# A change to a kernel

A Trainium2 kernel in Tile. Each change is traced through the code before it is run; then its result is given, and at the end why.

## The inputs

From the reference program:

~~~python
D_MODEL = 1024
BATCH = 1
SEQ = 512
DEPTH = 1
MLA_HEADS = D_MODEL // 128
QK_NOPE_DIM = 64
QK_ROPE_DIM = 32
V_HEAD_DIM = 64
Q_LORA_RANK = 3 * D_MODEL // 8
KV_LORA_RANK = D_MODEL // 4
MLA_WIDTH = MLA_HEADS * V_HEAD_DIM
CONV_CHANNELS = D_MODEL - MLA_WIDTH
CONV_WIDTH = 31
ROPE_THETA = 10000.0
Q_BLOCK = 128
N_EXPERTS = 16
CAPACITY_FACTOR = 2
D_FF_EXPERT = 2 * D_MODEL
IN_COLS = Q_LORA_RANK + KV_LORA_RANK + QK_ROPE_DIM + 2 * CONV_CHANNELS
DEEPNORM_ALPHA = (2.0 * DEPTH) ** 0.25
DEEPNORM_BETA = (8.0 * DEPTH) ** -0.25
LN_EPS = 1e-5
RMS_EPS = 1e-6
kernel_name = "hybrid_mla_conformer_ecmoe_deepnorm"
_drawn_inputs = setup_inputs
def setup_inputs(seed: int = 0) -> dict:
    key = jax.random.key(seed)
    ks = jax.random.split(key, 24)
    f32 = jnp.float32
    L = DEPTH
    def nrm(k, shape, scale):
        return jax.random.normal(k, shape, f32) * scale
    def gain(k, shape):
        return 1.0 + 0.02 * jax.random.normal(k, shape, f32)
    x = jax.random.normal(ks[0], (BATCH, SEQ, D_MODEL), f32)
    offsets = jax.random.randint(ks[1], (BATCH, 1), 0, 64, dtype=jnp.int32)
    positions = jnp.arange(SEQ, dtype=jnp.int32)[None, :] + offsets
    return {
        "x": x,
        "positions": positions,
        "emb_ln_g": gain(ks[2], (D_MODEL,)),
        "emb_ln_b": nrm(ks[3], (D_MODEL,), 0.02),
        "w_in": nrm(ks[4], (L, D_MODEL, IN_COLS), D_MODEL ** -0.5),
        "q_norm_g": gain(ks[5], (L, Q_LORA_RANK)),
        "w_qb": nrm(ks[6], (L, Q_LORA_RANK, MLA_HEADS * (QK_NOPE_DIM + QK_ROPE_DIM)), Q_LORA_RANK ** -0.5),
        "kv_norm_g": gain(ks[7], (L, KV_LORA_RANK)),
        "w_kvb": nrm(ks[8], (L, KV_LORA_RANK, MLA_HEADS * (QK_NOPE_DIM + V_HEAD_DIM)), KV_LORA_RANK ** -0.5),
        "conv_w": nrm(ks[9], (L, CONV_WIDTH, CONV_CHANNELS), CONV_WIDTH ** -0.5),
        "conv_b": nrm(ks[10], (L, CONV_CHANNELS), 0.02),
        "conv_ln_g": gain(ks[11], (L, CONV_CHANNELS)),
        "conv_ln_b": nrm(ks[12], (L, CONV_CHANNELS), 0.02),
        "w_o": nrm(ks[13], (L, MLA_WIDTH + CONV_CHANNELS, D_MODEL), D_MODEL ** -0.5 * DEEPNORM_BETA),
        "ln1_g": gain(ks[14], (L, D_MODEL)),
        "ln1_b": nrm(ks[15], (L, D_MODEL), 0.02),
        "w_router": nrm(ks[16], (L, D_MODEL, N_EXPERTS), D_MODEL ** -0.5),
        "w_gate": nrm(ks[17], (L, N_EXPERTS, D_MODEL, D_FF_EXPERT), D_MODEL ** -0.5),
        "w_up": nrm(ks[18], (L, N_EXPERTS, D_MODEL, D_FF_EXPERT), D_MODEL ** -0.5),
        "w_down": nrm(ks[19], (L, N_EXPERTS, D_FF_EXPERT, D_MODEL), D_FF_EXPERT ** -0.5 * DEEPNORM_BETA),
        "ln2_g": gain(ks[20], (L, D_MODEL)),
        "ln2_b": nrm(ks[21], (L, D_MODEL), 0.02),
    }
def setup_inputs(seed=0):
    import zlib
    import numpy as np
    out = dict(_drawn_inputs(seed))
    spreads = {}
    factors = {'q_norm_g': 8.0,
     'kv_norm_g': 8.0,
     'conv_b': 5.998,
     'conv_ln_g': 8.0,
     'conv_ln_b': 22.964,
     'ln1_g': 2.67,
     'ln1_b': 2.792,
     'ln2_g': 8.75,
     'ln2_b': 8.124}
    for name, (base, spread) in spreads.items():
        noise = np.random.default_rng([zlib.crc32(name.encode()), seed]).standard_normal(out[name].shape)
        drawn = base * np.exp(spread * noise) if base else spread * noise
        out[name] = __import__('jax').numpy.asarray(drawn.astype(out[name].dtype))
    for name, factor in factors.items():
        out[name] = (out[name] * factor).astype(out[name].dtype)
    return out
~~~

## The kernel

This version passes the check below. Parts that the changes do not touch are left out, as marked.

~~~python
from contextlib import ExitStack, contextmanager
import concourse.bass as bass
import concourse.tile as tile
from concourse import mybir
from concourse._compat import with_exitstack
F32 = mybir.dt.float32
F32R = mybir.dt.float32r
BF16 = mybir.dt.bfloat16
I32 = mybir.dt.int32
AF = mybir.ActivationFunctionType
OP = mybir.AluOpType
AX = mybir.AxisListType
D, S, TT, DC = 1024, 512, 4, 8
HEADS, NOPE, ROPE, VD = 8, 64, 32, 64
QR, KVR, CC, CW = 384, 256, 512, 31
E, CAP, FF = 16, 64, 2048
ALPHA = 2.0 ** 0.25
LN_EPS, RMS_EPS = 1e-5, 1e-6
QK_SCALE = (NOPE + ROPE) ** -0.5
MAGIC = 12582912.0
INV_2PI = 0.15915494309189535
PI_LO = 3.1415925
PREFETCH, LATE = 22, 14
IDLE = 4, 4, 7, 7, 4
TAIL = 2
RANK_AT = 0, 4
ORDER = (0, 0), (1, 0), (2, 0), (3, 0), (0, 1), (1, 1), (2, 1), (3, 1)
TAPS = ((0, 0), (0, 0), (4, 0), (4, 0))
WIN_GROUPS = (("a01", 672, 256), ("g01", 1184, 256), ("q1", 256, 256), ("q2", 512, 160), ("q0", 0, 256),
              ("a23", 928, 256), ("g23", 1440, 256))
def two_pi_parts():
    import numpy as np
    rest, parts = 2 * np.pi, []
    for bits in (8, 8, 8):
        e = int(np.floor(np.log2(rest)))
        q = 2.0 ** (e - bits + 1)
        p = float(np.floor(rest / q) * q)
        parts.append(p)
        rest -= p
    parts.append(float(np.float32(rest)))
    return parts
@with_exitstack
def layer_kernel(ctx, tc, x, positions, emb_ln_g, emb_ln_b, w_in, q_norm_g, w_qb, kv_norm_g, w_kvb,
# ... lines 44 to 46 left out
    slots = ctx.enter_context(tc.tile_pool(name="slots", bufs=1))
    keep = ctx.enter_context(tc.tile_pool(name="keep", bufs=1))
    low = [0]
    @contextmanager
    def filler(after=0):
        saved = tc.cur_priority
        low[0] = max(low[0], 100000 + after)
        tc.cur_priority = low[0]
        yield
        low[0] = tc.cur_priority
        tc.cur_priority = saved
    def slot(i, dt=F32):
        return slots.tile([128, 2048], dt, name=f"s{i}")
    def quarters(t):
        return [t[:, j * 512:(j + 1) * 512] for j in range(4)]
    def bcast(v, n):
        return bass.AP(tensor=v.tensor, offset=v.offset, ap=[[0, 128], [1, n]])
    def rows(v, n):
        return bass.AP(tensor=v.tensor, offset=v.offset, ap=[[128, n], [1, 128]])
# ... lines 66 to 68 left out
    def take_slot():
        i = n_taken[0]
        n_taken[0] += 1
        if i < len(first_ring):
            return slot(first_ring[i])
        return slot(ring[(i - len(first_ring)) % len(ring)])
    def quarter_tile(q):
        return slots.tile([128, S], F32, name=f"q{q}")
    def pair_tile(dt=F32R):
        return slots.tile([128, 2, S], dt, name="sq", bufs=2)
# ... lines 79 to 109 left out
    ident = keep.tile([128, 128], F32, name="ident")
    nc.vector.tensor_scalar(ident, jp, 0.0, None, op0=OP.is_equal)
    before = keep.tile([128, 128], BF16, name="before")
    nc.vector.tensor_scalar(before, jp, 0.0, None, op0=OP.is_gt)
    halves = keep.tile([128, 128], F32, name="halves")
# ... lines 115 to 120 left out
    ag = keep.tile([128, TT, 2], F32, name="ag")
    nc.vector.tensor_copy(ag[:, :, 1], tok_i)
    second = keep.tile([128, 1], F32, name="second")
    nc.vector.tensor_scalar(second, ag[:, 0, 1:2], 64.0, None, op0=OP.is_ge)
    idx = keep.tile([128, 1], I32, name="idx")
    ones_b = keep.tile([128, 128], BF16, name="ones_b")
    nc.vector.memset(ones_b, 1.0)
    nc.gpsimd.iota(iota_i, pattern=[[1, CAP]], base=0, channel_multiplier=0)
    iota = keep.tile([128, CAP], F32, name="iota")
    nc.vector.tensor_copy(iota, iota_i)
    gb = keep.tile([128, 4 * DC], F32, name="gb")
    half_n = keep.tile([128, 1], F32, name="half_n")
    nc.vector.memset(half_n, -0.5)
    h1 = keep.tile([128, TT, D], F32, name="h1")
    aff = keep.tile([128, TT, E], F32, name="aff")
    pos = keep.tile([128, TT, E], F32, name="pos")
    first_ring = [14, 8, 9, 11, 17, 6, 15, 16, 12, 13, 0, 1, 18, 7, 10, 2, 3, 4, 5, 19]
    ring = [r for r in first_ring if r < 18]
    def rstd_of(mv):
        nc.gpsimd.tensor_scalar(mv[:, 2:3], mv[:, 1:2], LN_EPS, None, op0=OP.add)
        nc.gpsimd.tensor_tensor(mv[:, 2:3], mv[:, 2:3], half_n, op=OP.pow)
        nc.vector.scalar_tensor_tensor(mv[:, 3:4], mv[:, 0:1], -1.0, mv[:, 2:3], op0=OP.mult, op1=OP.mult)
    def split(hi, lo, src, eng):
        nc.scalar.activation(hi, src, AF.Identity)
        eng.tensor_tensor(lo, src, hi.bitcast(F32), op=OP.subtract)
    ordered = set()
    def tensor(ins):
        if nc.tensor in ordered:
            tc.keep_in_program_order(ins)
    def vector(ins):
        if nc.vector in ordered:
            tc.keep_in_program_order(ins)
    lost = keep.tile([128, 2, TT, TT + 1], F32, name="lost")
    nc.vector.memset(lost, 0.0)
    nc.vector.tensor_scalar(lost[:, :, :, TT], ag[:, None, :, 1].to_broadcast([128, 2, TT]), 1.0 - S, None, op0=OP.add)
    def compare(e, t, here, mask):
        tensor(nc.tensor.transpose(here, aff[:, t, e:e + 1].to_broadcast([128, 128]), ident))
        for u in range(t + 1):
            vector(nc.vector.scalar_tensor_tensor(mask[:, u], here, aff[:, u, e:e + 1], ones_b if u < t else before,
                                                  op0=OP.is_le, op1=OP.mult, accum_out=lost[:, e % 2, u, t:t + 1]))
    def count(t, sums, mask):
        for u in range(t + 1):
            tensor(nc.tensor.matmul(sums[:, t:t + 1], mask[:, u], ones_b[:, :1], start=u == 0, stop=u == t))
    def rank(e, sums):
        both = keep.tile([128, TT], F32, name="both", bufs=2)
        nc.vector.reduce_sum(both, lost[:, e % 2], axis=AX.X)
        nc.vector.tensor_tensor(pos[:, :, e], sums, both, op=OP.subtract)
    def mask_tile(pool):
        return pool.tile([128, TT, 128], BF16, name="mask", bufs=4)
    def mm3(p, a, b, start, stop, **kw):
        tensor(nc.tensor.matmul(p, a[0], b[0], start=start, stop=False, **kw))
        tensor(nc.tensor.matmul(p, a[0], b[1], start=False, stop=False, **kw))
        tensor(nc.tensor.matmul(p, a[1], b[0], start=False, stop=stop, **kw))
    with ExitStack() as pre:
        tp = pre.enter_context(tc.tile_pool(name="pre", bufs=1))
        ps = pre.enter_context(tc.tile_pool(name="pre_ps", bufs=1, space=bass.MemoryType.PSUM))
        def bank(kind="pj"):
            return ps.tile([128, 512], F32, name=kind, bufs={"pj": 3, "tr": 2, "st": 1, "cn": 1, "cv": 1}[kind])
        n_tmp = [0]
        def tmp():
            n_tmp[0] += 1
            return quarter_tile(n_tmp[0] % 4)
        lat = quarters(slot(18))
        s19 = slot(19)
        G, V = nc.gpsimd, nc.vector
        xv = [h1[:, t, :] for t in range(TT)]
        for t in range(TT):
            nc.sync.dma_start(xv[t], x[0, t * 128:(t + 1) * 128, :])
        vrows = [tp.tile([n, 128], F32, name=f"vrow{i}") for i, n in enumerate((16, 17))]
        row_of = lambda r: (0, r) if r < 16 else (1, r - 16) if r < 33 else (2, r - 33)
        col = {}
        def load_rows(vectors):
            r0 = sum(n for n, _ in col.values())
            for name, v, n in vectors:
                i, r = row_of(r0)
                nc.scalar.dma_start(vrows[i][r:r + n, :], rows(v, n))
                col[name] = (n, r0)
                r0 += n
        raws = {}
        win_slots = [(6, 7), (8, 9), (10, 11), (12, 13)]
        def load_win(g):
            name, c0, n = WIN_GROUPS[g]
            raw = slot(14 + g % 2)[:, :8 * n].rearrange("p (c n) -> p c n", c=8)
            src = w_in[0, :, c0:c0 + n].rearrange("(c p) n -> p c n", p=128)
            raws[g] = raw
            return [lambda a=a: nc.sync.dma_start(raw[:, 4 * a:4 * a + 4], src[:, 4 * a:4 * a + 4]) for a in range(2)]
        win = {}
        def split_win(g, engines):
            name, c0, n = WIN_GROUPS[g]
            raw = raws.pop(g)
            hi, lo = (slot(i, F32R).rearrange("p (c n) -> p c n", c=8) for i in win_slots[g % 4])
            for j in range(2):
                win[c0 + 128 * j] = (hi, lo, 128 * j)
                for a in range(2):
                    eng = engines[2 * j + a]
                    cs, ns = slice(4 * a, 4 * a + 4), slice(128 * j, 128 * j + 128)
                    if name == "q2" and j:
                        for c in range(4 * a, 4 * a + 4):
                            kb = raw[:, c, None, 128:160].to_broadcast([128, 4, ROPE])
                            h4, l4 = (z[:, c, 128:].rearrange("p (r n) -> p r n", r=4) for z in (hi, lo))
                            nc.scalar.activation(h4, kb, AF.Identity)
                            eng.tensor_tensor(l4, kb, h4.bitcast(F32), op=OP.subtract)
                    else:
                        split(hi[:, cs, ns], lo[:, cs, ns], raw[:, cs, ns], eng)
                    yield
# ... lines 226 to 231 left out
        vcol = tp.tile([128, 65], F32, name="vcol")
        def to_columns(a, b):
            pv = bank("cn")
            nc.tensor.transpose(pv[:, :b - a], vrows[row_of(a)[0]], ident[:b - a, :b - a])
            nc.vector.tensor_copy(vcol[:, a:b], pv[:, :b - a])
        to_columns(0, 16)
        def vc(name, i):
            return vcol[:, col[name][1] + i:col[name][1] + i + 1]
        ones_f = tmp()[:, :128]
        nc.vector.memset(ones_f, 1.0)
        zeros = tp.tile([32, 1], F32, name="zeros")
        nc.vector.memset(zeros, 0.0)
        ones_r = tp.tile([128, 128], F32R, name="ones_r")
        nc.vector.tensor_copy(ones_r, ones_f)
        for t in range(TT):
            st = tp.tile([128, 2, 6], F32, name="st", bufs=2)
            for a in range(2):
                nc.vector.bn_stats(st[:, a, :], xv[t][:, a * 512:(a + 1) * 512])
            mv = tp.tile([128, 4], F32, name="mve", bufs=4)
            nc.vector.bn_aggr(mv[:, 0:2], st)
            rstd_of(mv)
            if t % 2:
                nc.vector.tensor_scalar(xv[t], xv[t], mv[:, 2:3], mv[:, 3:4], op0=OP.mult, op1=OP.add)
            else:
                nc.scalar.activation(xv[t], xv[t], AF.Identity, scale=mv[:, 2:3], bias=mv[:, 3:4])
        hhi = quarters(slot(2, F32R)) + quarters(slot(3, F32R))
        hlo = quarters(slot(4, F32R)) + quarters(slot(5, F32R))
        hT = list(zip(hhi, hlo))
        sp0, sp1 = split_win(0, [V, G, G, G]), split_win(1, [V, G, G, G])
        for sp in (sp0, sp1, sp0, sp1):
            next(sp)
        for c in range(DC):
            p = bank("tr")
            for t in range(TT):
                nc.tensor.transpose(p[:, t * 128:(t + 1) * 128], xv[t][:, c * 128:(c + 1) * 128], ident)
            nc.scalar.activation(hhi[c], p, AF.Identity, scale=vc("eg", c), bias=vc("eb", c))
            hf = tmp()
            nc.vector.tensor_scalar(hf, p, vc("eg", c), vc("eb", c), op0=OP.mult, op1=OP.add)
            nc.vector.tensor_tensor(hlo[c], hf, hhi[c].bitcast(F32), op=OP.subtract)
        for sp in (sp0, sp1, sp0, sp1):
            next(sp, None)
        def project(c0, kind="pj"):
            p = bank(kind)
            hi, lo, j = win[c0]
            for c in range(DC):
                mm3(p, (hi[:, c, j:j + 128], lo[:, c, j:j + 128]), hT[c], c == 0, c == DC - 1)
            return p
        load_rows((("qg", q_norm_g, 3), ("kg", kv_norm_g, 2), ("cb", conv_b, 4), ("cg", conv_ln_g, 4),
                   ("cbb", conv_ln_b, 4)))
        cwrow = tmp()[:CW]
        nc.scalar.dma_start(cwrow, conv_w[0])
        rr = tp.tile([128, 2], F32, name="rr")
# ... lines 284 to 287 left out
        pw = bank("cn")
        cw = tp.tile([128, 4, CW], F32, name="cw")
# ... lines 290 to 292 left out
        HP = S + CW - 1
        hp = [s19[:, j * HP:(j + 1) * HP] if j < 3 else tp.tile([128, HP], F32, name="hp") for j in range(4)]
        cva = quarters(slot(16))
# ... lines 296 to 298 left out
        def glu(j, n_act, n_pe):
            pa = project(QR + KVR + ROPE + j * 128)
            pg = project(QR + KVR + ROPE + CC + j * 128)
            sg = tmp()
            nc.scalar.activation(sg, pg, AF.Tanh, scale=0.5)
            nc.vector.scalar_tensor_tensor(hp[j][:, CW // 2:CW // 2 + S], sg, 1.0, pa, op0=OP.add, op1=OP.mult)
            src = [hp[j][:, k:k + S] for k in range(CW)]
            w = [cw[:, j, k:k + 1] for k in range(CW)]
            part = bank("cv")
            for k in range(n_act):
                if k:
                    pt = tmp()
                    nc.scalar.activation(pt, src[k], AF.Identity, scale=w[k])
                    nc.gpsimd.tensor_tensor(cva[j], cva[j], pt, op=OP.add)
                else:
                    nc.scalar.activation(cva[j], src[k], AF.Identity, scale=w[k], bias=vc("cb", j))
            with filler():
                for i in range(n_pe):
                    k = n_act + i
                    if i % 4 == 0:
                        dg = tmp()
                    d = dg[:, i % 4 * 128:(i % 4 + 1) * 128]
                    nc.gpsimd.tensor_tensor(d, ident, w[k].to_broadcast([128, 128]), op=OP.mult)
                    nc.tensor.matmul(part, d, src[k], start=i == 0, stop=i == n_pe - 1)
                last = CW - 1
                for k in range(n_act + n_pe, CW):
                    if k == 0:
                        nc.vector.tensor_scalar(part, src[k], w[k], vc("cb", j), op0=OP.mult, op1=OP.add)
                    else:
                        nc.vector.scalar_tensor_tensor(part if k < last or n_pe else cva[j], src[k], w[k],
                                                       cva[j] if k == n_act and not n_pe else part,
                                                       op0=OP.mult, op1=OP.add)
                if n_pe and n_act:
                    nc.vector.tensor_tensor(cva[j], part, cva[j], op=OP.add)
                elif n_pe:
                    nc.scalar.activation(cva[j], part, AF.Identity, bias=vc("cb", j))
        sinS, cosT = lat[2:]
        def rope_tables():
# ... lines 337 to 340 left out
            kk = tmp()
            nc.vector.tensor_scalar(kk, ang, INV_2PI, MAGIC, op0=OP.mult, op1=OP.add)
            nc.vector.tensor_scalar(kk, kk, MAGIC, None, op0=OP.subtract)
            for part in two_pi_parts():
                nc.vector.scalar_tensor_tensor(ang, kk, -part, ang, op0=OP.mult, op1=OP.add)
            nc.vector.tensor_scalar(ang, ang, PI_LO, -PI_LO, op0=OP.min, op1=OP.max)
            nc.scalar.activation(sinS, ang, AF.Sin, scale=rr[:, 1:2])
            nc.scalar.activation(cosT, ang, AF.Sin, scale=0.5)
            nc.vector.tensor_tensor(cosT, cosT, cosT, op=OP.mult)
            nc.vector.tensor_scalar(cosT, cosT, -2.0, 1.0, op0=OP.mult, op1=OP.add)
        def squares(p):
            sf = tmp()
            nc.scalar.activation(sf, p, AF.Square)
            sq = pair_tile()
            split(sq[:, 0], sq[:, 1], sf, nc.gpsimd)
            return sq
        def add_up(pst, sq, start, stop):
            nc.tensor.matmul(pst, ones_r, sq[:, 0], start=start, stop=False)
            nc.tensor.matmul(pst, ones_r, sq[:, 1], start=False, stop=stop)
        def root(p, scale, eps, rs):
            m = tmp()
            nc.vector.tensor_tensor(m.rearrange("p (t n) -> p t n", t=TT), p.rearrange("p (t n) -> p t n", t=TT),
                                    ident[:, None, :].to_broadcast([128, TT, 128]), op=OP.mult)
            nc.vector.reduce_sum(rs, m.rearrange("p (t n) -> p t n", t=TT), axis=AX.X)
            nc.gpsimd.tensor_scalar(rs, rs, scale, eps, op0=OP.mult, op1=OP.add)
            nc.gpsimd.tensor_tensor(rs, rs, half_n.to_broadcast([128, TT]), op=OP.pow)
        def root_row(p, scale, eps):
            rs = tp.tile([128, TT], F32, name="rs", bufs=2)
            root(p, scale, eps, rs)
            r = bank("cn")
            for t in range(TT):
                nc.tensor.transpose(r[:, t * 128:(t + 1) * 128], rs[:, t:t + 1].to_broadcast([128, 128]), ident)
            return r
        shuf = [(i + 16) % 32 for i in range(32)]
        def rope(p, dst):
            raw = tmp()
            nc.scalar.activation(raw, p, AF.Identity)
            sh = tmp()
            nc.vector.stream_shuffle(sh, raw, shuf)
            nc.gpsimd.tensor_tensor(raw, raw, cosT, op=OP.mult)
            nc.vector.tensor_tensor(sh, sh, sinS, op=OP.mult)
            nc.vector.tensor_tensor(sh, raw, sh, op=OP.add)
            split(dst[0], dst[1], sh, nc.gpsimd)
        def load(g):
            for ld in load_win(g):
                ld()
        def run(*gens):
            for g in gens:
                for _ in g:
                    pass
        GG = [G] * 4
        load(2)
        load(3)
        glu(0, *TAPS[0])
        rope_tables()
        run(split_win(2, GG))
        load(4)
        glu(1, *TAPS[1])
        run(split_win(3, GG))
        load(5)
        s0, s1, s17 = slot(0, F32R), slot(1, F32R), slot(17, F32R)
        cqn = list(zip(quarters(s0)[:3], quarters(s1)[:3]))
        ckvn = list(zip((quarters(s0)[3], quarters(s1)[3]), quarters(s17)[:2]))
        kraw = lat[:2]
        sqs = []
        pst = bank("st")
        for j in range(2):
            p = project(QR + j * 128)
            nc.scalar.activation(kraw[j], p, AF.Identity)
            sqs.append(squares(p))
            run(split_win(4, GG)) if j else None
        load(6)
        pk = project(QR + KVR)
        add_up(pst, sqs[0], True, False)
        add_up(pst, sqs[1], False, True)
        kpe = (quarters(s17)[3], tp.tile([128, S], F32R, name="kpe_lo"))
        rope(pk, kpe)
        run(split_win(5, GG))
        wq_raw = []
        for b in range(2):
            t = slot(15 - b)[:, :1152].rearrange("p (c n) -> p c n", c=3)
            nc.sync.dma_start(t, w_qb[0, :, b * 384:(b + 1) * 384].rearrange("(c p) n -> p c n", p=128))
            wq_raw.append(t)
        qsq = []
        pq = None
        for j in range(3):
            p = project(j * 128)
            if j == 0:
                r = root_row(pst, 1.0 / KVR, RMS_EPS)
                for i, (hi, lo) in enumerate(ckvn):
                    nc.vector.scalar_tensor_tensor(kraw[i], kraw[i], vc("kg", i), r, op0=OP.mult, op1=OP.mult)
                    split(hi, lo, kraw[i], nc.gpsimd)
                pq = bank("st")
            else:
                add_up(pq, qsq[j - 1], j == 1, False)
            nc.scalar.activation(cqn[j][0], p, AF.Identity, scale=vc("qg", j))
            nc.vector.scalar_tensor_tensor(cqn[j][1], p, vc("qg", j), cqn[j][0].bitcast(F32), op0=OP.mult, op1=OP.subtract)
            qsq.append(squares(p))
        run(split_win(6, GG))
        wkvb = slot(15).rearrange("p (c n) -> p c n", c=2)
        nc.sync.dma_start(wkvb, w_kvb[0].rearrange("(c p) n -> p c n", p=128))
        glu(2, *TAPS[2])
        add_up(pq, qsq[2], False, True)
        rq = tp.tile([128, TT], F32, name="rq")
        root(pq, 1.0 / (QR * QK_SCALE ** 2), RMS_EPS / QK_SCALE ** 2, rq)
        s12, s13 = slot(12, F32R), slot(13, F32R)
        wqn = list(zip(quarters(s12)[:3], quarters(s13)[:3]))
        wqr = [quarters(s12)[3], quarters(s13)[3], quarters(s17)[2]]
        for b in range(2):
            w4 = wq_raw[b].rearrange("p c (h f) -> p c h f", h=4)
            for c in range(3):
                hi, lo = (z[:, b * 256:(b + 1) * 256].rearrange("p (h f) -> p h f", h=4) for z in wqn[c])
                split(hi, lo, w4[:, c, :, :NOPE], nc.gpsimd)
                hi, lo = (wqr[c][:, k * 256 + b * 128:k * 256 + (b + 1) * 128].rearrange("p (h f) -> p h f", h=4)
# ... lines 455 to 463 left out
        def rotary(g):
            p = bank("cn")
            for c in range(3):
                w = tuple(wqr[c][:, k * 256 + g * 128:k * 256 + (g + 1) * 128] for k in range(2))
                mm3(p, w, cqn[c], c == 0, c == 2)
            qr[g] = pair_tile()
            rope(p, (qr[g][:, 0], qr[g][:, 1]))
# ... lines 471 to 477 left out
        zero = tp.tile([128, 1], F32, name="zero")
        nc.vector.memset(zero, 0.0)
        def copy_to(k, dst, src, r0):
            if k:
                nc.gpsimd.tensor_tensor(dst, src, zero[r0:r0 + dst.shape[0]].to_broadcast(dst.shape), op=OP.add)
            else:
                nc.scalar.activation(dst, src, AF.Identity)
        for qe, ke, qo, ko in qk:
            for k in range(2):
                copy_to(k, ke[k][64:96], kpe[k][64:96].bitcast(F32), 64)
                copy_to(k, ko[k][0:64], kpe[k][0:64].bitcast(F32), 0)
                copy_to(0, qo[k][0:32], zeros.to_broadcast([32, S]), 0)
        def heads(i, w, n, src, even, odd, kind):
            p = bank(kind)
            for c in range(n):
                mm3(p, tuple(z[:, i * 128:(i + 1) * 128] for z in w[c]), src[c], c == 0, c == n - 1)
            split(even[0][0:64], even[1][0:64], p[0:64], nc.vector)
            split(odd[0][64:128], odd[1][64:128], p[64:128], nc.vector)
        def keys(i, kind="cn"):
            qe, ke, qo, ko = qk[i % 2]
            heads(i, wkn, 2, ckvn, ke, ko, kind)
        def queries(i, kind="cn"):
            qe, ke, qo, ko = qk[i % 2]
            heads(i, wqn, 3, cqn, qe, qo, kind)
            for n, dst in ((2 * (i % 2), [z[64:96] for z in qe]), (2 * (i % 2) + 1, [z[32:64] for z in qo])):
                for k in range(2):
                    copy_to(k, dst[k], qr[i // 2][32 * n:32 * n + 32, k, :].bitcast(F32), 32 * n)
# ... lines 505 to 513 left out
        def load_wo(half, q, r):
            t = slot(r)
            if half == 0:
                nc.sync.dma_start(t.rearrange("p (c n) -> p c n", c=2),
                                  w_o[0, q * 256:q * 256 + 256, :].rearrange("(c p) n -> p c n", p=128))
            else:
                nc.sync.dma_start(t.rearrange("p (c n) -> p c n", c=4),
                                  w_o[0, 512:, q * 512:q * 512 + 512].rearrange("(c p) n -> p c n", p=128))
            return t.rearrange("p (c n) -> p c n", c=2)
        def split_wo(half, q, raw, pair, engines):
            hi, lo = (slot(i, F32R).rearrange("p (c n) -> p c n", c=2) for i in pair)
            for c in range(2):
                for a in range(2):
                    cs = slice(a * 512, (a + 1) * 512)
                    split(hi[:, c, cs], lo[:, c, cs], raw[:, c, cs], engines[2 * c + a])
            for c in range(2):
                for n in range(2):
                    i = (2 * q + c, n) if half == 0 else (4 + 2 * c + n, q)
                    wo[i] = tuple(z[:, c, n * 512:(n + 1) * 512] for z in (hi, lo))
        vrows.append(tp.tile([32, 128], F32, name="vrow0"))
        load_rows((("g1", ln1_g, 8), ("b1", ln1_b, 8), ("g2", ln2_g, 8), ("b2", ln2_b, 8)))
        to_columns(33, 65)
        nc.vector.tensor_copy(gb, vcol[:, 33:65])
        wr = tp.tile([128, DC, E], F32, name="wr")
        nc.scalar.dma_start(wr, w_router[0].rearrange("(c p) n -> p c n", p=128))
        pw = bank("cn")
        for c in range(DC):
            nc.tensor.matmul(pw[:, :E], gb[:, DC + c:DC + c + 1].to_broadcast([128, 128]), wr[:, c, :],
                             start=c == 0, stop=c == DC - 1)
        wr_b = tp.tile([128, E], F32, name="wr_b")
        nc.vector.tensor_copy(wr_b, pw[:, :E])
        nc.vector.tensor_tensor(wr, wr, gb[:, :DC, None].to_broadcast([128, DC, E]), op=OP.mult)
        ones_f = tmp()[:, :128]
        nc.vector.memset(ones_f, 1.0)
        pw = bank("cn")
        for c in range(DC):
            nc.tensor.matmul(pw[:, :E], ones_f, wr[:, c, :], start=c == 0, stop=c == DC - 1)
        nc.vector.scalar_tensor_tensor(wr, pw[:, None, :E].to_broadcast([128, DC, E]), -1.0 / D, wr,
                                       op0=OP.mult, op1=OP.add)
        emb_gb = [[sinS, cosT], lat[:2]]
        for a, v in enumerate((emb_ln_g, emb_ln_b)):
            for half in range(2):
                nc.sync.dma_start(emb_gb[a][half], bcast(v[half * 512:(half + 1) * 512], 512))
        def residual(t, half):
            cs = slice(half * 512, (half + 1) * 512)
            for a, op in enumerate((OP.mult, OP.add)):
                tc.keep_in_program_order(
                    nc.gpsimd.tensor_tensor(xv[t][:, cs], xv[t][:, cs], emb_gb[a][half], op=op))
        grp = list(zip(quarters(slot(7, F32R)), quarters(slot(10, F32R))))
        rinv = tp.tile([128, TT, HEADS], F32, name="rinv")
        pT, po, sc = {}, {}, {}
        pr_ring = quarters(slot(11))
        def scores(i, t):
# ... lines 567 to 572 left out
            for s in range(2):
                h = 2 * i + s
                m = tp.tile([128, 1], F32, name="mx", bufs=4)
# ... lines 576 to 581 left out
        def transpose_p(i, t):
            if t % 2 == 0:
                pT[i, t // 2] = slot(8 + t // 2).rearrange("p (s a n) -> p s a n", s=2, a=4)
            for s in range(2):
                pr = sc[i, t][s]
                pt = bank("tr")
                for k in range(TT):
                    nc.tensor.transpose(pt[:, k * 128:(k + 1) * 128], pr[:, k * 128:(k + 1) * 128], ident)
                dst = pT[i, t // 2][:, s, :, (t % 2) * 128:(t % 2 + 1) * 128]
                src = pt.rearrange("p (a n) -> p a n", a=4)
                nc.scalar.activation(dst, src, AF.Identity)
            nc.vector.reciprocal(rinv[:, t, 2 * i:2 * i + 2], rinv[:, t, 2 * i:2 * i + 2])
        def p_v(i, a):
            if a == 0:
                po[i] = bank("st")
            for k in range(TT):
                for s in range(2):
                    h = 2 * i + s
                    nc.tensor.matmul(po[i][s * 64:(s + 1) * 64, a * 256:(a + 1) * 256], vt[k][:, h * VD:(h + 1) * VD],
                                     pT[i, a][:, s, k, :], start=k == 0, stop=k == TT - 1)
        def finish(i):
            pr_b = bank("tr")
            for t in range(TT):
                for s in range(2):
                    h = 2 * i + s
                    nc.tensor.matmul(pr_b[s * 64:(s + 1) * 64, t * 128:(t + 1) * 128],
                                     rinv[:, t, h:h + 1].to_broadcast([128, 64]), ident, start=True, stop=True)
            rb = tmp()
            nc.scalar.activation(rb, pr_b, AF.Identity)
            of = tmp()
            nc.vector.tensor_tensor(of, po[i], rb, op=OP.mult)
            split(grp[i][0], grp[i][1], of, nc.gpsimd)
        def channel_sum(src):
            p = bank("cn")
            sqs = []
            for j in range(4):
                sq = pair_tile()
                split(sq[:, 0], sq[:, 1], src(j), nc.gpsimd)
                add_up(p, sq, j == 0, j == 3)
            return p
        def conv_mean():
            return channel_sum(lambda j: cva[j])
        def conv_norm(pm):
            def centred(j):
                nc.vector.scalar_tensor_tensor(cva[j], pm, -1.0 / CC, cva[j], op0=OP.mult, op1=OP.add)
                sq = lat[j % 2]
                nc.scalar.activation(sq, cva[j], AF.Square)
                return sq
            return channel_sum(centred)
        def conv_out(pvv):
            cr = root_row(pvv, 1.0 / CC, LN_EPS)
            cg_hi = quarters(slot(19, F32R))
            cg_lo = [z[:, a] for z in (pair_tile(), pair_tile()) for a in range(2)]
            for j in range(4):
                nc.vector.tensor_tensor(cva[j], cva[j], cr, op=OP.mult)
                sf = lat[j % 2]
                nc.scalar.activation(sf, cva[j], AF.Silu, scale=vc("cg", j), bias=vc("cbb", j))
                split(cg_hi[j], cg_lo[j], sf, nc.gpsimd)
                grp.append((cg_hi[j], cg_lo[j]))
        def at(n):
            if n == 9:
                raws["A"] = load_wo(0, 0, 6), load_wo(0, 1, 15)
            if n == 11:
                split_wo(0, 0, raws["A"][0], (12, 13), [G] * 4)
            if n == 13:
                split_wo(0, 1, raws["A"][1], (0, 1), [G] * 4)
                raws["B"] = load_wo(1, 0, 6), load_wo(1, 1, 15)
            if 1 <= n < 9:
                residual((n - 1) // 2, (n - 1) % 2)
# ... lines 651 to 670 left out
        st1 = [tp.tile([128, 2, 6], F32, name="st1", bufs=4) for _ in range(TT)]
# ... lines 672 to 684 left out
        def take(steps, n=5):
            for _ in range(n):
                next(steps, None)
# ... lines 688 to 690 left out
        pm = conv_mean()
# ... lines 692 to 701 left out
        def turn(t, q):
            seg = xv[t][:, q * 512:(q + 1) * 512]
            p = bank("tr")
            for c in range(4):
                tensor(nc.tensor.transpose(p[:, c * 128:(c + 1) * 128], seg[:, c * 128:(c + 1) * 128], ident))
            hTt[t, q] = tmp()
            nc.scalar.activation(hTt[t, q], p, AF.Identity)
        def moments(t):
            mvs[t] = mv = tp.tile([128, 4], F32, name="mv1", bufs=4)
            nc.vector.bn_aggr(mv[:, 0:2], st1[t])
            rstd_of(mv)
        sums, firsts = bank("cn"), [bank("cv"), bank("st")]
        def first_counts(e):
            return firsts[e][:, 256:256 + TT]
        def logits(t, q):
            return sums[:, (2 * t + q) * E:(2 * t + q + 1) * E]
        def route(t, q):
            for c in range(4 * q, 4 * q + 4):
                tensor(nc.tensor.matmul(logits(t, q), hTt[t, q][:, (c % 4) * 128:(c % 4 + 1) * 128], wr[:, c, :],
                                        start=c % 4 == 0, stop=c % 4 == 3))
        def affinity(t):
            lg = tp.tile([128, 2, E], F32, name="lg", bufs=2)
# ... lines 724 to 727 left out
            sm = tp.tile([128, 4], F32, name="sm", bufs=2)
            vector(nc.vector.reduce_max(sm[:, 0:1], lg, axis=AX.X, negate=True))
            ex = tp.tile([128, E], F32, name="ex", bufs=2)
# ... lines 731 to 734 left out
        def normalise(t):
            tc.keep_in_program_order(
                nc.scalar.activation(xv[t], xv[t], AF.Identity, scale=mvs[t][:, 2:3], bias=mvs[t][:, 3:4]))
        masks = {}
        def begin_ranks(t, e):
            masks[t, e] = mask_tile(tp)
            compare(e, t, firsts[e][:, t % 2 * 128:(t % 2 + 1) * 128], masks[t, e])
        def end_ranks(t):
            for e in range(2):
                count(t, first_counts(e), masks.pop((t, e)))
        def idle(i):
            p = bank()
            for _ in range(IDLE[i]):
                tensor(nc.tensor.matmul(p[:, :128], ident, ident, start=True, stop=True))
# ... lines 749 to 797 left out
    wk = ctx.enter_context(tc.tile_pool(name="work", bufs=2))
    ps = ctx.enter_context(tc.tile_pool(name="moe_ps", bufs=1, space=bass.MemoryType.PSUM))
    def spread(dst, c0, scale):
        for q in range(2):
            p = ps.tile([128, 512], F32, name="sg", bufs=2)
            for c in range(4):
                cc = c0 + 4 * q + c
                nc.tensor.transpose(p[:, c * 128:(c + 1) * 128], gb[:, cc:cc + 1].to_broadcast([128, 128]), ident)
            nc.scalar.activation(dst[:, q * 512:(q + 1) * 512], p, AF.Identity, scale=scale)
    def start_acc():
        tiles = [slot(18), slot(19)]
        gb_t = take_slot()
        gb_l = [gb_t[:, a * D:(a + 1) * D] for a in range(2)]
        for a in range(2):
            spread(gb_l[a], a * DC, ALPHA)
        for t in range(TT):
            acc.append(tiles[t // 2][:, t % 2 * D:(t % 2 + 1) * D])
            for a, op in enumerate((OP.mult, OP.add)):
                eng = nc.gpsimd if t == 0 else nc.vector
                eng.tensor_tensor(acc[t], acc[t] if a else h1[:, t, :], gb_l[a], op=op)
    def gather(pair):
        oh = wk.tile([128, TT, 2 * CAP], F32, name="oh", bufs=1)
        xg = wk.tile([128, DC, 2 * CAP], F32, name="xg", bufs=1)
# ... lines 821 to 825 left out
        for c0 in range(0, DC, width):
            p = ps.tile([128, 512], F32, name="sg", bufs=2)
# ... lines 828 to 836 left out
        for s in range(1 if pair == E // 2 - 1 else 2):
            gate = wk.tile([128, TT, 2, CAP], F32, name="gate", bufs=1)
            ab = aff[:, :, 2 * pair + s, None, None].to_broadcast([128, TT, 2, CAP])
            nc.gpsimd.tensor_tensor(gate, oh4[:, :, s, None, :].to_broadcast([128, TT, 2, CAP]), ab, op=OP.mult)
            p = ps.tile([128, 512], F32, name="sg", bufs=2)
# ... lines 842 to 846 left out
    def scatter(y, g, e):
        for t in range(TT):
            pp = []
            for hf in range(2):
                p = ps.tile([128, 512], F32, name="sg", bufs=2)
                nc.tensor.matmul(p, g[hf * 64:(hf + 1) * 64, t * 128:(t + 1) * 128], y[hf * 64:(hf + 1) * 64, :],
                                 start=True, stop=True)
                pp.append(p)
            for hf in range(2):
                a = acc[t][:, hf * 512:(hf + 1) * 512]
                nc.vector.tensor_tensor(a, pp[hf], a, op=OP.add)
    def last_rows():
        nc.vector.tensor_copy(ag[:, :, 0], aff[:, :, E - 1])
        p = ps.tile([128, 512], F32, name="sg", bufs=2)
        for hf in range(2):
            for t in range(TT):
                nc.tensor.matmul(p[hf * 64:(hf + 1) * 64, :2], hot[E // 2 - 1][:, t, CAP:], ag[:, t],
                                 start=t == 0, stop=t == TT - 1)
        gi = wk.tile([128, 2], F32, name="gi", bufs=1)
        nc.vector.tensor_copy(gi, p[:, :2])
        nc.vector.scalar_tensor_tensor(idx, gi[:, 1:2], 2.0, second, op0=OP.mult, op1=OP.add)
        return gi[:, 0:1]
    def norm_rows():
        for t in range(TT):
# ... lines 871 to 873 left out
            mv = wk.tile([128, 4], F32, name="mv2", bufs=4)
# ... lines 875 to 888 left out
    for e in range(E):
# ... lines 890 to 894 left out
        for k in range(2):
            p = ps.tile([128, 2, 512], F32, name=f"gu{k}")
            for c in range(DC):
                if e == 0 and k == 0:
                    xg = next(nxt)
                if c == RANK_AT[1] and k == RANK_AT[0] and e + 2 < E:
                    pr = ps.tile([128, 512], F32, name="tr")
# ... lines 902 to 928 left out
        py = ps.tile([128, 512], F32, name="py")
# ... lines 930 to 942 left out
        for b in range(2):
            p = ps.tile([128, 512], F32, name="tr")
# ... lines 945 to 950 left out
        if last:
# ... lines 952 to 960 left out
            st2 = [wk.tile([128, 2, 6], F32, name="st2", bufs=4) for _ in range(TT)]
            norm_rows()
            eps2 = keep.tile([128, 1], F32, name="eps2")
            nc.vector.memset(eps2, LN_EPS)
            warm = keep.tile([128, 1], F32, name="warm")
# ... lines 966 to 983 left out
    mv = wk.tile([128, 5], F32, name="mvr", bufs=1)
    nc.vector.bn_aggr(mv[:, 0:2], st2[0][:, 0, :])
    pm = ps.tile([128, 512], F32, name="tr")
# ... lines 987 to 998 left out
_INS = ["x", "positions", "emb_ln_g", "emb_ln_b", "w_in", "q_norm_g", "w_qb", "kv_norm_g", "w_kvb",
        "conv_w", "conv_b", "conv_ln_g", "conv_ln_b", "w_o", "ln1_g", "ln1_b", "w_router",
        "w_gate", "w_up", "w_down", "ln2_g", "ln2_b"]
def _rope_rows():
    import numpy as np
    half = ROPE // 2
    inv = (np.float32(10000.0) ** (-np.arange(half, dtype=np.float32) / np.float32(half))).astype(np.float32)
    p = np.arange(128)
    return np.stack([inv[p % half], np.where(p % ROPE < half, -1.0, 1.0)], axis=1).astype(np.float32)
def kernel(**inputs):
# ... lines 1009 to 1013 left out
    for name in _INS + ["rope_rows"]:
        a = np.ascontiguousarray(_rope_rows() if name == "rope_rows" else inputs[name])
        arrays[f"in_{name}_dram"] = a
        args.append(nc.dram_tensor(f"in_{name}_dram", a.shape, mybir.dt.from_np(a.dtype), kind="ExternalInput").ap())
    args.append(nc.dram_tensor("out_0_dram", (1, S, D), F32, kind="ExternalOutput").ap())
# ... lines 1019 to 1023 left out
~~~

## The check

Each version is built for the chip and then run in the instruction-level simulator with its race detector on. The run must end, and the outputs must be finite and agree with the reference within bounds. A version can fail by a data race, a semaphore race, a deadlock, NaN or inf, wrong values, a read of memory that it has not written, or a refusal by the build. The simulator fills memory that was never written with NaN and refuses most reads of bytes that still belong to an earlier tile. Tile gives a tile its slot at its first write; tiles of one tag take their slots in the order in which the code first writes them, while other ready work may be reordered; a deadlock over slots is found when the kernel is built.

## Change 1, to the kernel above

~~~diff
--- before.py
+++ after.py
@@ -23,6 +23,11 @@
 PREFETCH, LATE = 22, 14
 IDLE = 4, 4, 7, 7, 4
 TAIL = 2
+PIN = lambda nc: (nc.gpsimd,)
+W0 = W1 = (0, 0, 0, 0)
+SPC = ()
+NSP = 0
+CL = 1
 RANK_AT = 0, 4
 ORDER = (0, 0), (1, 0), (2, 0), (3, 0), (0, 1), (1, 1), (2, 1), (3, 1)
 TAPS = ((0, 0), (0, 0), (4, 0), (4, 0))
@@ -136,20 +141,23 @@
     pos = keep.tile([128, TT, E], F32, name="pos")
     first_ring = [14, 8, 9, 11, 17, 6, 15, 16, 12, 13, 0, 1, 18, 7, 10, 2, 3, 4, 5, 19]
     ring = [r for r in first_ring if r < 18]
+    ordered = set()
+    def pin(engine, ins):
+        if engine in ordered:
+            tc.keep_in_program_order(ins)
+    def tensor(ins):
+        pin(nc.tensor, ins)
+    def vector(ins):
+        pin(nc.vector, ins)
+    def scalar(ins):
+        pin(nc.scalar, ins)
     def rstd_of(mv):
         nc.gpsimd.tensor_scalar(mv[:, 2:3], mv[:, 1:2], LN_EPS, None, op0=OP.add)
         nc.gpsimd.tensor_tensor(mv[:, 2:3], mv[:, 2:3], half_n, op=OP.pow)
-        nc.vector.scalar_tensor_tensor(mv[:, 3:4], mv[:, 0:1], -1.0, mv[:, 2:3], op0=OP.mult, op1=OP.mult)
+        vector(nc.vector.scalar_tensor_tensor(mv[:, 3:4], mv[:, 0:1], -1.0, mv[:, 2:3], op0=OP.mult, op1=OP.mult))
     def split(hi, lo, src, eng):
-        nc.scalar.activation(hi, src, AF.Identity)
-        eng.tensor_tensor(lo, src, hi.bitcast(F32), op=OP.subtract)
-    ordered = set()
-    def tensor(ins):
-        if nc.tensor in ordered:
-            tc.keep_in_program_order(ins)
-    def vector(ins):
-        if nc.vector in ordered:
-            tc.keep_in_program_order(ins)
+        scalar(nc.scalar.activation(hi, src, AF.Identity))
+        pin(eng, eng.tensor_tensor(lo, src, hi.bitcast(F32), op=OP.subtract))
     lost = keep.tile([128, 2, TT, TT + 1], F32, name="lost")
     nc.vector.memset(lost, 0.0)
     nc.vector.tensor_scalar(lost[:, :, :, TT], ag[:, None, :, 1].to_broadcast([128, 2, TT]), 1.0 - S, None, op0=OP.add)
@@ -183,6 +191,7 @@
         lat = quarters(slot(18))
         s19 = slot(19)
         G, V = nc.gpsimd, nc.vector
+        CADD = G
         xv = [h1[:, t, :] for t in range(TT)]
         for t in range(TT):
             nc.sync.dma_start(xv[t], x[0, t * 128:(t + 1) * 128, :])
@@ -243,33 +252,51 @@
         nc.vector.memset(zeros, 0.0)
         ones_r = tp.tile([128, 128], F32R, name="ones_r")
         nc.vector.tensor_copy(ones_r, ones_f)
-        for t in range(TT):
-            st = tp.tile([128, 2, 6], F32, name="st", bufs=2)
-            for a in range(2):
-                nc.vector.bn_stats(st[:, a, :], xv[t][:, a * 512:(a + 1) * 512])
-            mv = tp.tile([128, 4], F32, name="mve", bufs=4)
-            nc.vector.bn_aggr(mv[:, 0:2], st)
-            rstd_of(mv)
-            if t % 2:
-                nc.vector.tensor_scalar(xv[t], xv[t], mv[:, 2:3], mv[:, 3:4], op0=OP.mult, op1=OP.add)
-            else:
-                nc.scalar.activation(xv[t], xv[t], AF.Identity, scale=mv[:, 2:3], bias=mv[:, 3:4])
         hhi = quarters(slot(2, F32R)) + quarters(slot(3, F32R))
         hlo = quarters(slot(4, F32R)) + quarters(slot(5, F32R))
         hT = list(zip(hhi, hlo))
-        sp0, sp1 = split_win(0, [V, G, G, G]), split_win(1, [V, G, G, G])
-        for sp in (sp0, sp1, sp0, sp1):
+        sp0, sp1 = split_win(0, [V if i else G for i in W0]), split_win(1, [V if i else G for i in W1])
+        mve = [tp.tile([128, 4], F32, name="mve", bufs=4) for _ in range(TT)]
+        def xhat(t):
+            mv = mve[t]
+            vector(nc.vector.scalar_tensor_tensor(mv[:, 3:4], mv[:, 0:1], -1.0, mv[:, 2:3], op0=OP.mult, op1=OP.mult))
+            if t % 2:
+                vector(nc.vector.tensor_scalar(xv[t], xv[t], mv[:, 2:3], mv[:, 3:4], op0=OP.mult, op1=OP.add))
+            else:
+                scalar(nc.scalar.activation(xv[t], xv[t], AF.Identity, scale=mv[:, 2:3], bias=mv[:, 3:4]))
+        ordered.update(PIN(nc))
+        for t in range(TT):
+            st = tp.tile([128, 2, 6], F32, name="st", bufs=2)
+            mv = mve[t]
+            for a in range(2):
+                vector(nc.vector.bn_stats(st[:, a, :], xv[t][:, a * 512:(a + 1) * 512]))
+                if a == 0 and t > 1:
+                    xhat(t - 2)
+            vector(nc.vector.bn_aggr(mv[:, 0:2], st))
+            pin(G, nc.gpsimd.tensor_scalar(mv[:, 2:3], mv[:, 1:2], LN_EPS, None, op0=OP.add))
+            pin(G, nc.gpsimd.tensor_tensor(mv[:, 2:3], mv[:, 2:3], half_n, op=OP.pow))
+        xhat(2)
+        for sp in (sp0, sp1)[:NSP]:
+            next(sp)
+        xhat(3)
+        for sp in (sp0, sp1)[NSP:]:
             next(sp)
         for c in range(DC):
             p = bank("tr")
             for t in range(TT):
                 nc.tensor.transpose(p[:, t * 128:(t + 1) * 128], xv[t][:, c * 128:(c + 1) * 128], ident)
-            nc.scalar.activation(hhi[c], p, AF.Identity, scale=vc("eg", c), bias=vc("eb", c))
+            scalar(nc.scalar.activation(hhi[c], p, AF.Identity, scale=vc("eg", c), bias=vc("eb", c)))
             hf = tmp()
-            nc.vector.tensor_scalar(hf, p, vc("eg", c), vc("eb", c), op0=OP.mult, op1=OP.add)
-            nc.vector.tensor_tensor(hlo[c], hf, hhi[c].bitcast(F32), op=OP.subtract)
+            vector(nc.vector.tensor_scalar(hf, p, vc("eg", c), vc("eb", c), op0=OP.mult, op1=OP.add))
+            vector(nc.vector.tensor_tensor(hlo[c], hf, hhi[c].bitcast(F32), op=OP.subtract))
+            if c in SPC:
+                for sp in (sp0, sp1):
+                    next(sp)
+        if CL:
+            ordered.clear()
         for sp in (sp0, sp1, sp0, sp1):
             next(sp, None)
+        ordered.clear()
         def project(c0, kind="pj"):
             p = bank(kind)
             hi, lo, j = win[c0]
@@ -348,15 +375,17 @@
             nc.scalar.activation(cosT, ang, AF.Sin, scale=0.5)
             nc.vector.tensor_tensor(cosT, cosT, cosT, op=OP.mult)
             nc.vector.tensor_scalar(cosT, cosT, -2.0, 1.0, op0=OP.mult, op1=OP.add)
-        def squares(p):
+        def squares(p, total=None):
             sf = tmp()
             nc.scalar.activation(sf, p, AF.Square)
+            if total is not None:
+                nc.gpsimd.tensor_tensor(sf, total, sf, op=OP.add)
+            return sf
+        def add_up(pst, total):
             sq = pair_tile()
-            split(sq[:, 0], sq[:, 1], sf, nc.gpsimd)
-            return sq
-        def add_up(pst, sq, start, stop):
-            nc.tensor.matmul(pst, ones_r, sq[:, 0], start=start, stop=False)
-            nc.tensor.matmul(pst, ones_r, sq[:, 1], start=False, stop=stop)
+            split(sq[:, 0], sq[:, 1], total, nc.gpsimd)
+            for i in range(2):
+                nc.tensor.matmul(pst, ones_r, sq[:, i], start=i == 0, stop=i == 1)
         def root(p, scale, eps, rs):
             m = tmp()
             nc.vector.tensor_tensor(m.rearrange("p (t n) -> p t n", t=TT), p.rearrange("p (t n) -> p t n", t=TT),
@@ -402,17 +431,16 @@
         cqn = list(zip(quarters(s0)[:3], quarters(s1)[:3]))
         ckvn = list(zip((quarters(s0)[3], quarters(s1)[3]), quarters(s17)[:2]))
         kraw = lat[:2]
-        sqs = []
+        sq = None
         pst = bank("st")
         for j in range(2):
             p = project(QR + j * 128)
             nc.scalar.activation(kraw[j], p, AF.Identity)
-            sqs.append(squares(p))
+            sq = squares(p, sq)
             run(split_win(4, GG)) if j else None
         load(6)
         pk = project(QR + KVR)
-        add_up(pst, sqs[0], True, False)
-        add_up(pst, sqs[1], False, True)
+        add_up(pst, sq)
         kpe = (quarters(s17)[3], tp.tile([128, S], F32R, name="kpe_lo"))
         rope(pk, kpe)
         run(split_win(5, GG))
@@ -421,8 +449,7 @@
             t = slot(15 - b)[:, :1152].rearrange("p (c n) -> p c n", c=3)
             nc.sync.dma_start(t, w_qb[0, :, b * 384:(b + 1) * 384].rearrange("(c p) n -> p c n", p=128))
             wq_raw.append(t)
-        qsq = []
-        pq = None
+        sq = None
         for j in range(3):
             p = project(j * 128)
             if j == 0:
@@ -430,17 +457,15 @@
                 for i, (hi, lo) in enumerate(ckvn):
                     nc.vector.scalar_tensor_tensor(kraw[i], kraw[i], vc("kg", i), r, op0=OP.mult, op1=OP.mult)
                     split(hi, lo, kraw[i], nc.gpsimd)
-                pq = bank("st")
-            else:
-                add_up(pq, qsq[j - 1], j == 1, False)
             nc.scalar.activation(cqn[j][0], p, AF.Identity, scale=vc("qg", j))
             nc.vector.scalar_tensor_tensor(cqn[j][1], p, vc("qg", j), cqn[j][0].bitcast(F32), op0=OP.mult, op1=OP.subtract)
-            qsq.append(squares(p))
+            sq = squares(p, sq)
         run(split_win(6, GG))
         wkvb = slot(15).rearrange("p (c n) -> p c n", c=2)
         nc.sync.dma_start(wkvb, w_kvb[0].rearrange("(c p) n -> p c n", p=128))
         glu(2, *TAPS[2])
-        add_up(pq, qsq[2], False, True)
+        pq = bank("st")
+        add_up(pq, sq)
         rq = tp.tile([128, TT], F32, name="rq")
         root(pq, 1.0 / (QR * QK_SCALE ** 2), RMS_EPS / QK_SCALE ** 2, rq)
         s12, s13 = slot(12, F32R), slot(13, F32R)
@@ -534,20 +559,19 @@
         load_rows((("g1", ln1_g, 8), ("b1", ln1_b, 8), ("g2", ln2_g, 8), ("b2", ln2_b, 8)))
         to_columns(33, 65)
         nc.vector.tensor_copy(gb, vcol[:, 33:65])
-        wr = tp.tile([128, DC, E], F32, name="wr")
-        nc.scalar.dma_start(wr, w_router[0].rearrange("(c p) n -> p c n", p=128))
-        pw = bank("cn")
-        for c in range(DC):
-            nc.tensor.matmul(pw[:, :E], gb[:, DC + c:DC + c + 1].to_broadcast([128, 128]), wr[:, c, :],
-                             start=c == 0, stop=c == DC - 1)
-        wr_b = tp.tile([128, E], F32, name="wr_b")
-        nc.vector.tensor_copy(wr_b, pw[:, :E])
-        nc.vector.tensor_tensor(wr, wr, gb[:, :DC, None].to_broadcast([128, DC, E]), op=OP.mult)
+        wr2 = tp.tile([128, DC, 2, E], F32, name="wr2")
+        nc.scalar.dma_start(wr2[:, :, 1], w_router[0].rearrange("(c p) n -> p c n", p=128))
+        for a in range(2):
+            nc.vector.tensor_tensor(wr2[:, :, a], wr2[:, :, 1], gb[:, a * DC:(a + 1) * DC, None].to_broadcast([128, DC, E]),
+                                    op=OP.mult)
         ones_f = tmp()[:, :128]
         nc.vector.memset(ones_f, 1.0)
         pw = bank("cn")
         for c in range(DC):
-            nc.tensor.matmul(pw[:, :E], ones_f, wr[:, c, :], start=c == 0, stop=c == DC - 1)
+            nc.tensor.matmul(pw[:, :2 * E], ones_f, wr2[:, c].rearrange("p a e -> p (a e)"), start=c == 0, stop=c == DC - 1)
+        wr_b = tp.tile([128, E], F32, name="wr_b")
+        nc.vector.tensor_copy(wr_b, pw[:, E:2 * E])
+        wr = wr2[:, :, 0]
         nc.vector.scalar_tensor_tensor(wr, pw[:, None, :E].to_broadcast([128, DC, E]), -1.0 / D, wr,
                                        op0=OP.mult, op1=OP.add)
         emb_gb = [[sinS, cosT], lat[:2]]
@@ -611,23 +635,25 @@
             of = tmp()
             nc.vector.tensor_tensor(of, po[i], rb, op=OP.mult)
             split(grp[i][0], grp[i][1], of, nc.gpsimd)
-        def channel_sum(src):
+        def conv_mean():
+            total = lat[0]
+            for j in range(1, 4):
+                nc.gpsimd.tensor_tensor(total, total if j > 1 else cva[0], cva[j], op=OP.add)
             p = bank("cn")
-            sqs = []
+            add_up(p, total)
+            return p
+        def conv_norm(pm):
+            sq = None
             for j in range(4):
-                sq = pair_tile()
-                split(sq[:, 0], sq[:, 1], src(j), nc.gpsimd)
-                add_up(p, sq, j == 0, j == 3)
+                nc.vector.scalar_tensor_tensor(cva[j], pm, -1.0 / CC, cva[j], op0=OP.mult, op1=OP.add)
+                sf = lat[j % 2]
+                nc.scalar.activation(sf, cva[j], AF.Square)
+                if j:
+                    CADD.tensor_tensor(sf, sq, sf, op=OP.add)
+                sq = sf
+            p = bank("cn")
+            add_up(p, sq)
             return p
-        def conv_mean():
-            return channel_sum(lambda j: cva[j])
-        def conv_norm(pm):
-            def centred(j):
-                nc.vector.scalar_tensor_tensor(cva[j], pm, -1.0 / CC, cva[j], op0=OP.mult, op1=OP.add)
-                sq = lat[j % 2]
-                nc.scalar.activation(sq, cva[j], AF.Square)
-                return sq
-            return channel_sum(centred)
         def conv_out(pvv):
             cr = root_row(pvv, 1.0 / CC, LN_EPS)
             cg_hi = quarters(slot(19, F32R))
~~~

### Trace

1. The diff, hunk by hunk.
   - Constants: `PIN`, `W0`, `W1`, `SPC = ()`, `NSP = 0` and `CL = 1` are added.
   - Helpers: `ordered` and `tensor`/`vector` move above `rstd_of`, and `pin` and `scalar` are added. `split` and `rstd_of` now pin their instructions when their engine is in `ordered`.
   - `CADD = G` is a name for gpsimd.
   - Embedding norm: the loop is interleaved through `xhat`. It touches tags `st` (2 bufs) and `mve` (4 bufs), and `xv`. The advances of `sp0` and `sp1` change; these write slots 6, 7 and 8, 9.
   - `squares`/`add_up`: squares are summed on gpsimd in `q0..q3` tiles, then one pair tile of tag `sq` feeds two matmuls.
   - K and Q loops: they follow that form; `pq = bank("st")` moves after `glu(2)`.
   - Router weights: `wr2` [128, 8, 2, 16] replaces `wr`, and one matmul chain gives 32 columns in bank `cn`.
   - Conv norm: sums are made in `lat[0]` and `lat[1]`, then `add_up`.

2. Helper hunk. `ordered` is empty until `ordered.update(PIN(nc))`, which puts only gpsimd in it. While it is set, the gpsimd instructions pinned are the `mv` add and pow for t = 0..3, then the subtracts of `split`. Could this order close a cycle? The pow for t needs `bn_aggr` of t, which needs the DMA of `xv[t]`. None of these waits for a later gpsimd instruction. The split subtracts need the raw loads and the scalar copies, which also wait for no later gpsimd work. The order is satisfiable.

3. Norm loop. At t = 0 and 1 no `xhat` runs. At t = 2, `xhat(0)` follows the first `bn_stats`; at t = 3, `xhat(1)`; then `xhat(2)` and `xhat(3)`. Each reads `mv[:, 0:1]` and `mv[:, 2:3]`, written earlier in code by `bn_aggr` and the pow. Columns 2 and 3 are written before they are scale and bias. `xv[t]` is overwritten only after both `bn_stats` of that t. Four `mve` tiles have four slots. This closes.

4. Generator advances. `split_win` has one `yield` per pass over `for j in range(2)` and `for a in range(2)`, so four pieces: (0,0), (0,1), (1,0), (1,1). Before the change, `for sp in (sp0, sp1, sp0, sp1): next(sp)` made two, and the `next(sp, None)` loop after the transposes two more: four each.
   After the change:
   - `(sp0, sp1)[:NSP]` with NSP = 0 is empty.
   - `(sp0, sp1)[NSP:]` is `(sp0, sp1)`, one advance each: piece (0,0).
   - `if c in SPC` with `SPC = ()` never holds for c = 0..7.
   - The closing `for sp in (sp0, sp1, sp0, sp1): next(sp, None)` gives two each: (0,1) and (1,0).
   The total is three. Piece (1,1) is never issued for group 0 or group 1.

5. Is that piece finished elsewhere? The later printed runs are `run(split_win(2, GG))` to `run(split_win(6, GG))`, all new generators for other groups. No printed line advances `sp0` or `sp1` again. The gaps after this point surround code that, in the earlier form, had exhausted generators to deal with, and the hunk at this place shows no further advance. So `hi[:, 4:8, 128:256]` and `lo[:, 4:8, 128:256]` stay unwritten in slots 6, 7 (a01) and 8, 9 (g01).

6. Is the region read? The third advance enters j = 1 and first sets `win[c0 + 128 * j] = (hi, lo, 128 * j)`, so `win[800]` and `win[1312]` exist and no key error stops the build. `glu(1, *TAPS[1])` calls `project(672 + 128)` = `project(800)` and `project(1184 + 128)` = `project(1312)`. In `project`, c = 0..3 read columns 128:256 written by piece (1,0). At c = 4, `mm3` takes `hi[:, 4, 128:256]` as the stationary operand, from bytes that this tile never wrote. c = 5, 6, 7 do the same, as do the `lo` parts. `glu(0)` uses j = 0 only and is complete. The `slot` calls for these groups make new tiles, so earlier content under `s6..s9` would belong to another tile, and untouched bytes would be the simulator's NaN fill. Either way it is a read without a write.

7. Remaining: squares in the K and Q loops. `sf` takes successive tiles of `q0..q3`. In the Q loop call them a, a+1, a+2 for j = 0, 1, 2. `glu(2, 4, 0)` then takes `sg` in a+3 and `pt` in a, a+1, a+2, while `add_up(pq, sq)` reads the a+2 tile later in the code. Does the last `pt` deadlock on it? It waits for the slot, but `add_up` needs only its own sum, a `sq` pair slot and bank `st`; it needs nothing of that `pt`, and `ordered` is empty, so it can be issued first. No cycle is found.

8. Router. `wr2[:, :, 0]` is weight times gain, read from the `[:, :, 1]` half before a = 1 multiplies that half in place by the bias part. The matmul of ones over 32 columns sums both halves: columns 0:16 feed the centring and 16:32 give `wr_b`. Both are written before they are read, and 32 fp32 columns fit a bank.

9. Conv sums. `conv_mean` adds `cva[0..3]` into `lat[0]` on gpsimd, all SBUF, which suits the Trainium skill's statement that GpSimd cannot access PSUM. In `conv_norm`, j = 2 writes `lat[0]` while `sq` is `lat[1]`, so the running sum is not overwritten before it is added. The printed `residual` calls, the readers of `lat` as `emb_gb`, come earlier in the code. This closes.

10. Weighing. The only fault found is certain on every schedule: three advances of a four-piece generator leave a quarter of two weight groups unwritten, and `glu(1)` reads it. NaN in the convolution branch would be its consequence, so the forecast is the unwritten read, with NaN the nearest alternative name.

Verdict before the run: it reads memory that it has not written, or goes out of bounds (chance of passing: 3 in 100).

### Result

The version read memory that it had not written, or went out of bounds.

~~~text
RuntimeError: Attempt to read data for sbuf tensor s6_165 (id: 43) accessed memory that's uninitialized
~~~

## Trying a fix

Steps 4 to 6 found this fault. The `s6_165` of the message fits the `s6` tile that holds `hi` of `a01`, whose piece (1,1) is never issued. The repair has to supply a fourth advance of `sp0` and `sp1`; the closing loop keeps the moved work late.

~~~diff
--- before.py
+++ after.py
@@ -295,5 +295,5 @@
         if CL:
             ordered.clear()
-        for sp in (sp0, sp1, sp0, sp1):
+        for sp in (sp0, sp1) * 4:
             next(sp, None)
         ordered.clear()
~~~

Four rounds drain both generators whatever `NSP` and `SPC` hold, since `next(sp, None)` does nothing once one is exhausted. Both weight groups are then whole before `project` reads them, and no tile or slot is added. The failing version already built, so a slot deadlock is unlikely. The remaining risk is a fault in the new sums or router weights, which the early stop hid; steps 7 to 9 make that small. Chance of passing: 90 in 100.

The patched version passed the check.

The run passed, so all four pieces of both groups are issued in time and the outputs agree with the reference within the bounds; the patched version was not run on a chip. The patch cures the fault and gives up nothing. "whatever `NSP` and `SPC` hold" is false: four matches in `SPC` would make five advances over four `yield`s, and the `next(sp)` there, which has no default, would raise `StopIteration`.

## Why change 1 failed

The deciding rule comes from the code and the check: each byte that a plain matmul reads needs a write first, and a generator issues only the pieces it is advanced through. Before the change, two advances of each generator before the transposes and two after covered its four pieces. A chip would be harmed too, since the code then multiplies by whatever those bytes hold.

The trace in hindsight. Steps 4 to 6 decided it, and they hold on the count of advances and on the reader, `project(800)`.

Step 1 is too broad in saying that `rstd_of` now pins its instructions: only its vector instruction goes through `vector`, and its two gpsimd instructions stay unpinned. This does not touch the fault.

Step 5 is false in "had exhausted generators": four advances issue all four pieces but leave each generator suspended at its fourth `yield`. That step also leaned on left-out lines for there being no later advance; the result bears it out.

Step 9's "come earlier in the code" rests on left-out lines, because the calls of `at`, which holds the `residual` calls, are not printed.

The patched version's pass settles step 7's slot question and steps 8 and 9 for the simulator, since it leaves those parts of the change as they were. No second fault showed.

To carry over. When a change redistributes `next` calls over a generator that issues instructions, count the advances for the actual constants against its `yield`s, and trace any unissued piece to its first reader.
